# A change to a kernel

A Trainium2 kernel in Tile. Each change is traced through the code before it is run; then its result is given, and at the end why.

## The inputs

From the reference program:

~~~python
D_MODEL = 1024
BATCH = 1
SEQ = 1024
DEPTH = 2
N_MIXERS = 2
HG_HEADS = 8
HG_DK = D_MODEL // HG_HEADS
HG_DV = D_MODEL // HG_HEADS
HG_KDIM = HG_HEADS * HG_DK
HG_VDIM = HG_HEADS * HG_DV
HG_CHUNK = 64
N_HGRN = (DEPTH + 1) // 2
LRU_WIDTH = D_MODEL
LRU_BLOCKS = 4
LRU_BW = LRU_WIDTH // LRU_BLOCKS
CONV_WIDTH = 4
LRU_C = 8.0
N_LRU = DEPTH // 2
D_FF = ((8 * D_MODEL // 3 + 255) // 256) * 256
EPS = 1e-6
kernel_name = "hgrn2_rglru_interleaved_trunk"
_drawn_inputs = setup_inputs
def setup_inputs(seed: int = 0) -> dict:
    key = jax.random.key(seed)
    ks = jax.random.split(key, 24)
    f32 = jnp.float32
    D = D_MODEL
    def nrm(k, shape, fan_in):
        return jax.random.normal(k, shape, f32) * (fan_in ** -0.5)
    x = jax.random.normal(ks[0], (BATCH, SEQ, D), f32)
    norm_mix = 1.0 + 0.02 * jax.random.normal(ks[1], (DEPTH, D), f32)
    norm_ffn = 1.0 + 0.02 * jax.random.normal(ks[2], (DEPTH, D), f32)
    norm_final = 1.0 + 0.02 * jax.random.normal(ks[3], (D,), f32)
    hgrn_w_in = nrm(ks[4], (N_HGRN, D, 2 * HG_KDIM + 2 * HG_VDIM), D)
    hgrn_lb = 0.1 * jax.random.normal(ks[5], (N_HGRN + 1, HG_KDIM), f32)
    hgrn_norm = 1.0 + 0.02 * jax.random.normal(ks[6], (N_HGRN, HG_DV), f32)
    hgrn_w_out = nrm(ks[7], (N_HGRN, HG_VDIM, D), HG_VDIM)
    lru_w_in = nrm(ks[8], (N_LRU, D, 2 * LRU_WIDTH), D)
    lru_conv_w = nrm(ks[9], (N_LRU, CONV_WIDTH, LRU_WIDTH), CONV_WIDTH)
    lru_conv_b = 0.01 * jax.random.normal(ks[10], (N_LRU, LRU_WIDTH), f32)
    lru_wa = nrm(ks[11], (N_LRU, LRU_BLOCKS, LRU_BW, LRU_BW), LRU_BW)
    lru_ba = 0.01 * jax.random.normal(ks[12], (N_LRU, LRU_WIDTH), f32)
    lru_wx = nrm(ks[13], (N_LRU, LRU_BLOCKS, LRU_BW, LRU_BW), LRU_BW)
    lru_bx = 0.01 * jax.random.normal(ks[14], (N_LRU, LRU_WIDTH), f32)
    a0 = jax.random.uniform(ks[15], (N_LRU, LRU_WIDTH), f32, 0.9, 0.999)
    s = a0 ** (1.0 / LRU_C)
    lru_lambda = jnp.log(s) - jnp.log1p(-s)
    lru_w_out = nrm(ks[16], (N_LRU, LRU_WIDTH, D), LRU_WIDTH)
    ffn_w_in = nrm(ks[17], (DEPTH, D, 2 * D_FF), D)
    ffn_w_out = nrm(ks[18], (DEPTH, D_FF, D), D_FF)
    return {"x": x, "norm_mix": norm_mix, "norm_ffn": norm_ffn, "norm_final": norm_final,
            "hgrn_w_in": hgrn_w_in, "hgrn_lb": hgrn_lb, "hgrn_norm": hgrn_norm, "hgrn_w_out": hgrn_w_out,
            "lru_w_in": lru_w_in, "lru_conv_w": lru_conv_w, "lru_conv_b": lru_conv_b,
            "lru_wa": lru_wa, "lru_ba": lru_ba, "lru_wx": lru_wx, "lru_bx": lru_bx,
            "lru_lambda": lru_lambda, "lru_w_out": lru_w_out,
            "ffn_w_in": ffn_w_in, "ffn_w_out": ffn_w_out}
def setup_inputs(seed=0):
    import zlib
    import numpy as np
    out = dict(_drawn_inputs(seed))
    spreads = {}
    factors = {'norm_ffn': 2.933,
     'norm_final': 27.164,
     'hgrn_lb': 6.736,
     'hgrn_norm': 4.136,
     'lru_ba': 200.0,
     'lru_bx': 64.0,
     'lru_conv_b': 8.0,
     'lru_wa': 3.044}
    for name, (base, spread) in spreads.items():
        noise = np.random.default_rng([zlib.crc32(name.encode()), seed]).standard_normal(out[name].shape)
        drawn = base * np.exp(spread * noise) if base else spread * noise
        out[name] = __import__('jax').numpy.asarray(drawn.astype(out[name].dtype))
    for name, factor in factors.items():
        out[name] = (out[name] * factor).astype(out[name].dtype)
    return out
~~~

## The kernel

This version passes the check below. Parts that the changes do not touch are left out, as marked.

~~~python
import math
from contextlib import ExitStack
import concourse.bass as bass
import concourse.tile as tile
from concourse import mybir
from concourse.masks import make_identity
from concourse._compat import with_exitstack
F32 = mybir.dt.float32
F32R = mybir.dt.float32r
I32 = mybir.dt.int32
U8 = mybir.dt.uint8
AF = mybir.ActivationFunctionType
ALU = mybir.AluOpType
P = 128
H = 512
EPS = 1e-6
GELU_C = 0.7978845608028654
N_ST, N_OUT = 7000.0, 1500.0
BLO = "010"
DELAY = {
    "n10": (7000.0, 3000.0),
    "n11": (6400.0, 2500.0),
    "n20": (7000.0, 3000.0),
    "n21": (7000.0, 3000.0),
    "n30": (8300.0, 3650.0),
    "n31": (3900.0, 4450.0),
}
TAILS = (1, 3)
GRP = 4
LASTO = ((0, 0), None, (1, 0), None, (0, 1), (1, 1))
G_PL = 5500.0
LATE = 1
LASTC = 2
N_F, N_G = 2000.0, 2000.0
XC = 8, 0
Q1, Q2, Q3, Q4 = 4000.0, 600.0, 9000.0, 4
W_AT = (4, 6)
AHEAD = 3
NBT = 1
BT = ("F", "slab")
WL = "01000"
G_LV, G_PK, G_PU, G_PO, LAG = 1300.0, 1000.0, 1500.0, 5500.0, 1000.0
# ... lines 43 to 66 left out
):
    nc = tc.nc
    _, S, D = x.shape
    KT = D // P
    NHALF = S // H
    CPH = H // P
    DFF = ffn_w_out.shape[1]
    NH = hgrn_w_in.shape[2] // (4 * P)
    NB = lru_wa.shape[1]
    cp = ctx.enter_context(tc.tile_pool(name="const", bufs=1))
    sp = ctx.enter_context(tc.tile_pool(name="work", bufs=2))
    ps = ctx.enter_context(tc.tile_pool(name="psum", bufs=8, space=bass.MemoryType.PSUM))
    dp = ctx.enter_context(tc.tile_pool(name="spill", bufs=1, space=bass.MemoryType.DRAM))
    keep = tc.keep_in_program_order
    fix = [True]
    def ordered(f):
        def g(*args, **kwargs):
            ins = f(*args, **kwargs)
            return keep(ins) if fix[0] else ins
        return g
    tt = ordered(nc.vector.tensor_tensor)
    ts = ordered(nc.vector.tensor_scalar)
    stt = ordered(nc.vector.scalar_tensor_tensor)
# ... lines 90 to 93 left out
    BUFS = {"slab": 57, "x": 16, "raw": 6, "whi": 6, "wlo": 6, "F": 1}
    def t2k(tag, name, dtype=F32):
        return sp.tile([P, H], dtype, tag=tag, name=name, bufs=BUFS.get(tag, 2))
    def slab(name, dtype=F32):
        return t2k("slab", name, dtype)
    def psb(name):
        return ps.tile([P, H], F32, tag="p", name=name, bufs=8)
    def pe(ins):
        return keep(ins)
    ident = cp.tile([P, P], F32, name="ident")
    make_identity(nc, ident[:])
    ones = cp.tile([P, P], F32, name="ones")
    nc.vector.memset(ones[:], 1.0)
    identi = cp.tile([P, P], U8, name="identi")
    nc.vector.tensor_copy(identi[:], ident[:])
    masks = {}
    def make_mask(m):
# ... lines 111 to 125 left out
        mi = cp.tile([P, P], U8, name=f"mask{m}")
# ... lines 127 to 129 left out
    xd = {(d, half): dp.tile([P, H], F32, name=f"xd{d}_{half}") for half in range(NHALF) for d in range(KT)}
    def half_of(d, half):
        if (d, half) not in xT:
            xT[d, half] = t2k("x", f"xT{d}_{half}")
        return xT[d, half][:]
    def put_away(d, half):
        nc.sync.dma_start(xd[d, half][:], half_of(d, half))
        del xT[d, half]
    def bring_back(ds, half):
        for d in ds:
            keep(nc.sync.dma_start(half_of(d, half), xd[d, half][:]))
    xr, sq0 = {}, {}
    def load_x(half, d):
        xr[half, d] = slab(f"xr{half}_{d}")
        dma(
            xr[half, d][:].rearrange("p (c f) -> p c f", f=P),
            x[0, half * H : (half + 1) * H, d * P : (d + 1) * P].rearrange("(c p) f -> p c f", p=P),
        )
    def turn_x(half, d):
        pt = psb(f"ptx{half}_{d}")
        for i in range(CPH):
            pe(nc.tensor.transpose(pt[:, i * P : (i + 1) * P], xr[half, d][:, i * P : (i + 1) * P], ident[:]))
        return pt
    def square_x(half, d):
        sq = t2k("A" if d else "u", f"sqx{half}_{d}")
        act(sq[:], xr[half, d][:], AF.Square)
        if d:
            keep(nc.gpsimd.tensor_tensor(sq0[half][:], sq0[half][:], sq[:], ALU.add))
        else:
            sq0[half] = sq
    def factors_x(half):
        st = sp.tile([P, CPH], F32, tag="st0", name=f"st0_{half}")
        sq = sq0[half][:].rearrange("p (c f) -> p c f", f=P)
        keep(nc.vector.tensor_reduce(st[:], sq, mybir.AxisListType.X, ALU.add))
        rs = cp.tile([P, CPH], F32, name=f"rsx{half}")
        vcopy(rs[:], rsqrt(f"n0{half}", st[:], 1.0 / D, CPH))
        return rs[:]
    def split(name, src, tag="slab", lo_engine=None, kept=False):
        hi = t2k({"slab": "slab", "w": "whi"}[tag], f"hi_{name}", F32R)
        lo = t2k({"slab": "slab", "w": "wlo"}[tag], f"lo_{name}", F32R)
        act(hi[:], src, AF.Copy)
        ins = (lo_engine.tensor_tensor if lo_engine else tt)(lo[:], src, hi[:], ALU.subtract)
        if kept:
            keep(ins)
        return hi, lo
    def halves(name, src, lo_engine=None):
        hi, lo = slab(f"hi_{name}", F32R), slab(f"lo_{name}", F32R)
        act(hi[:], src, AF.Copy)
        sub = (lo_engine or nc.vector).tensor_tensor
        return (hi, lo), lambda: keep(sub(lo[:], src, hi[:], ALU.subtract))
    def load(name, src):
        raw = t2k("raw", f"raw_{name}")
        w = raw[:]
        if len(src.shape) == 3:
            w = w.rearrange("p (k f) -> p k f", k=src.shape[1])
        dma(w, src)
        return raw[:]
    def w_cols(name, w, c0, tag="w", lo_engine=None):
        src = w[:, c0 : c0 + P].rearrange("(k p) f -> p k f", p=P)
        raws = [load(f"{name}_{j}", src[:, 4 * j : 4 * j + 4, :]) for j in range(KT // 4)]
        res = []
        for j, raw in enumerate(raws):
            hi, lo = split(f"{name}_{j}", raw, tag, lo_engine)
            res += [(hi[:, k * P : (k + 1) * P], lo[:, k * P : (k + 1) * P]) for k in range(4)]
        return res
    def w_row(name, w, r, lo_engine=None, tag="w"):
        raws = [load(f"{name}_{j}", w[r : r + P, j * H : (j + 1) * H]) for j in range(D // H)]
        res = []
        for j, raw in enumerate(raws):
            hi, lo = split(f"{name}_{j}", raw, tag, lo_engine)
            res += [(hi[:, k * P : (k + 1) * P], lo[:, k * P : (k + 1) * P]) for k in range(4)]
        return res
    clock = [0.0]
    jobs, cores = [], []
    def step(c):
        try:
            c[1] = clock[0] + next(c[0])
        except StopIteration:
            (cores if c in cores else jobs).remove(c)
    def tick(ns):
        clock[0] += ns
        for c in jobs[:]:
            if c[1] <= clock[0]:
                step(c)
        for c in cores[:2]:
            if c[1] <= clock[0]:
                step(c)
    def start(gen):
        c = [gen, clock[0]]
        jobs.append(c)
        return c
    def finish(c):
        while c in jobs:
            step(c)
    def gemm(pt, ops, first=True, last=True, skip=False, ns=648):
        n = len(ops)
        for i, ((wh, wl), (xh, xl)) in enumerate(ops):
            st = (first and i == 0, last and i == n - 1)
            pe(mm(pt, wh, xh, start=st[0], stop=False, skip_group_check=skip))
            pe(mm(pt, wh, xl, start=False, stop=False, skip_group_check=skip))
            pe(mm(pt, wl, xh, start=False, stop=st[1], skip_group_check=skip))
            tick(ns)
    def rsqrt(name, src, scale, n):
        m = sp.tile([P, n], F32, tag="rs_m", name=f"rm_{name}")
        ts(m[:], src, scale, EPS, ALU.mult, ALU.add)
        yi = sp.tile([P, n], I32, tag="rs_i", name=f"ri_{name}")
        ts(yi[:], m[:].bitcast(I32), -0.5, 1597463007.0, ALU.mult, ALU.add)
        y = yi[:].bitcast(F32)
        for it in range(3):
            a = sp.tile([P, n], F32, tag="rs_a", name=f"ra_{name}_{it}")
            yn = sp.tile([P, n], F32, tag="rs_y", name=f"ry_{name}_{it}")
# ... lines 241 to 244 left out
        return y
    def norm_stats(name, half):
        acc = t2k("u", f"acc_{name}")
        act(acc[:], half_of(0, half), AF.Square)
        for d in range(1, KT):
            sq = t2k("A", f"sq_{name}_{d}")
            act(sq[:], half_of(d, half), AF.Square)
            tt(acc[:], acc[:], sq[:], ALU.add)
        yield DELAY[name][0]
        st = psb(f"st_{name}")
        for i in range(CPH):
            pe(mm(st[:, i : i + 1], acc[:, i * P : (i + 1) * P], ones[:, 0:1], start=True, stop=True))
        return rsqrt(name, st[:, :CPH], 1.0 / D, CPH)
    def row_scale(name, rs, n_bc):
        dg = sp.tile([P, CPH, P], F32, tag="slab", name=f"dg_{name}", bufs=BUFS["slab"])
        tt(
            dg[:],
            ident[:].unsqueeze(1).to_broadcast([P, CPH, P]),
            rs.unsqueeze(2).to_broadcast([P, CPH, P]),
            ALU.mult,
        )
        yield n_bc
        bc = psb(f"bc_{name}")
        for i in range(CPH):
            pe(mm(bc[:, i * P : (i + 1) * P], ones[:], dg[:, i, :], start=True, stop=True))
        return bc
    hn = {}
    def norm_half(name, wname, wi, half):
        nm = f"{name}{half}"
        rs = yield from norm_stats(nm, half)
        bc = yield from row_scale(nm, rs, DELAY[nm][1])
        hn[half] = []
        for d in range(KT):
            h = slab(f"hf_{nm}_{d}")
            stt(h[:], half_of(d, half), pc(wname, wi * KT + d), bc[:], ALU.mult, ALU.mult)
            hi, lo = split(f"hn_{nm}_{d}", h[:], lo_engine=nc.gpsimd if d % 2 else None)
            hn[half].append((hi[:], lo[:]))
            yield 0.0
    sops = {}
    def norm_strassen(name, wname, wi, half):
        nm = f"{name}{half}"
        rs = yield from norm_stats(nm, half)
        bc = yield from row_scale(nm, rs, DELAY[nm][1])
        K2 = KT // 2
        def normed(d):
            h = slab(f"hs_{nm}_{d}")
            ins = stt(h[:], half_of(d, half), pc(wname, wi * KT + d), bc[:], ALU.mult, ALU.mult)
            if half:
                keep(ins)
            put_away(d, half)
            return h
        if half == 0:
            sops["f"] = []
            for d in range(KT):
                h = normed(d)
                sops["f"].append(h)
                key = "11" if d < K2 else "21"
                sops.setdefault(key, []).append(split(f"b_{nm}_{d}", h[:], lo_engine=nc.gpsimd))
            return
        b11, b21 = sops["f"][:K2], sops["f"][K2:]
        pool = nc.gpsimd.tensor_tensor
        b12, t = [], []
        def part(key, j, src, on_pool=False):
            r, low = halves(f"{key}_{nm}_{j}", src[:], nc.gpsimd if on_pool else None)
            def end():
                low()
                sops.setdefault(key, []).append(r)
            return end
        def step_22(j):
            t.append(normed(K2 + j))
            return part("22", j, t[j])
        def step_12(j):
            b12.append(normed(j))
        def step_t3(j):
            keep(tt(t[j][:], t[j][:], b12[j][:], ALU.subtract))
            return part("t3", j, t[j])
        def step_t2(j):
            keep(tt(t[j][:], t[j][:], b11[j][:], ALU.add))
            return part("t2", j, t[j])
        low = None
        steps = [(step_22, j) for j in range(K2)]
        steps += [s for j in range(K2) for s in ((step_12, j), (step_t3, j))]
        steps += [(step_t2, j) for j in range(K2)]
        for f, j in steps:
            nxt = f(j)
            yield 0.0
            if nxt is None:
                continue
            if low:
                low()
            low = nxt
        low()
        yield 0.0
        for j in range(K2):
            pool(b11[j][:], b12[j][:], b11[j][:], ALU.subtract)
            pool(b21[j][:], t[j][:], b21[j][:], ALU.subtract)
        for key, v in (("t1", b11), ("t4", b21)):
            for j in range(K2):
                part(key, j, v[j], key == "t4")()
                yield 0.0
    def hn_ops(ws, half):
        return list(zip(ws, hn[half]))
    def add_x(d, half, po):
        xs = half_of(d, half)
        tt(xs, xs, po[:], ALU.add)
    rates = []
    def lower_bounds():
        lbm, lb0, lb1, omlb = small("lbm"), small("lb0"), small("lb1"), small("omlb")
        tt(lbm[:], pcs("lb", 0, KT), pcs("lb", KT, KT), ALU.max)
        tt(lb0[:], pcs("lb", 0, KT), lbm[:], ALU.subtract)
        tt(lb1[:], pcs("lb", KT, KT), lbm[:], ALU.subtract)
        act(lb0[:], lb0[:], AF.Exp)
        act(lb1[:], lb1[:], AF.Exp)
        tt(lb0[:], lb0[:], lb1[:], ALU.add)
        nc.vector.reciprocal(lb0[:], lb0[:])
        tt(omlb[:], lb1[:], lb0[:], ALU.mult)
        return omlb
    def hgrn(norms, after):
        w_in, w_out = hgrn_w_in[0], hgrn_w_out[0]
        KD = NH * P
        operand, side, second, factors, raws = norms
        ws0, omlb = [], []
        ats = [sp.tile([P, CPH, P], F32, tag="slab", name=f"at{i}", bufs=BUFS["slab"]) for i in range(2)]
        n_at = [0]
        state = {}
        def core(h, half, hd, qt, ft, kt, vt, sink, flags):
            nm = f"{h}_{half}"
            ct = lambda a, c: a[:, c * P : (c + 1) * P]
            at = ats[n_at[0] % 2]
            n_at[0] += 1
            lv = psb(f"lv0_{nm}")
            for c in range(CPH):
                pe(mm(ct(lv, c), ct(kt, c), ct(qt, c), start=True, stop=True))
            nc.vector.copy_predicated(
                at[:], identi[:].unsqueeze(1).to_broadcast([P, CPH, P]), lv[:].rearrange("p (c t) -> p c t", t=P)
# ... lines 380 to 460 left out
            ss = sp.tile([P, CPH], F32, tag="ss", name=f"ss_{nm}")
# ... lines 462 to 482 left out
        def drain(n=0):
            while len(cores) > n:
                step(cores[0])
        def drain_tail(n=0):
            for c in cores[: max(len(cores) - n, 0)]:
                while c in cores and not c[2]["tail"]:
                    step(c)
        def value_split(hp, j, raw, lo_engine=None):
            hi, lo = split(f"v{hp}_{j}", raw, "w", lo_engine, bool(lo_engine))
            return [(hi[:, k * 2 * P : (k + 1) * 2 * P], lo[:, k * 2 * P : (k + 1) * 2 * P]) for k in range(2)]
        def value_weights(hp):
            raws = [value_load(hp, j) for j in range(KT // 2)]
            return [w for j, raw in enumerate(raws) for w in value_split(hp, j, raw)]
        def values_out(hp, half, c2, pv):
            vt = slab(f"vt_{hp}_{half}_{c2}")
            for cc in range(2):
                q = slice(cc * 2 * P, (cc + 1) * 2 * P)
                c = 2 * c2 + cc
                act(vt[:, q], pv[:, q], AF.Copy, scale=factors.get(factors.rs, half)[:, c : c + 1])
            return vt
# ... lines 503 to 525 left out
        def values(hp, half, wv):
            vt = []
            for c2 in range(CPH // 2):
                pv = psb(f"pv_{hp}_{half}_{c2}")
                for cc in range(2):
                    t = slice((2 * c2 + cc) * P, (2 * c2 + cc + 1) * P)
                    ops = [((xh[:, t], xl[:, t]), w) for (xh, xl), w in zip(hn[half], wv)]
                    gemm(pv[:, cc * 2 * P : (cc + 1) * 2 * P], ops, ns=327)
                if c2 == 0 and hp:
                    drain_tail(1 - half)
                vt.append(values_out(hp, half, c2, pv))
            return vt
# ... lines 538 to 540 left out
            def projected(n, w, o):
                pt = psb(f"p{n}_{nm}")
                gemm(pt[:], hn_ops(w, half))
                tt(o[:], pt[:], factors.get(factors.bc, half)[:], ALU.mult)
            def silu(o, name):
                sg = t2k("A", f"sg_{name}")
                act(sg[:], o[:], AF.Sigmoid)
                tt(o[:], o[:], sg[:], ALU.mult)
                return o
# ... lines 550 to 563 left out
            def gate():
                gt = slab(f"g_{nm}")
                projected("g", wg, gt)
                if not late:
                    drain(1)
                flags["g"] = silu(gt, f"g{nm}")
# ... lines 570 to 575 left out
        def out_w(hp, j, tag="w"):
            res = []
            for h in (2 * hp, 2 * hp + 1):
                hi, lo = split(f"ho{h}_{j}", load(f"ho{h}_{j}", w_out[h * P : (h + 1) * P, j * H : (j + 1) * H]), tag, nc.gpsimd)
                res.append((hi, lo))
            return res
        def out_half(hps, j, wss, hf):
            G = H // P
# ... lines 584 to 596 left out
        def out_pair(hp, j, ws, halves=range(NHALF)):
            for hf in halves:
                out_half([hp], j, [ws], hf)
# ... lines 600 to 636 left out
        for args in last:
            out_pair(*args, [0])
        n0 = start(after(0))
        for args in last:
# ... lines 641 to 663 left out
    def lru(norms, after):
        w_in, w_out = lru_w_in[0], lru_w_out[0]
        TB = lru_wa.shape[2] // P
        W = NB * TB * P
        tails, carry = {}, {}
        nhz, ncz = rates
        def conv_half(n, half, ws):
            res = []
            for i in range(TB):
# ... lines 673 to 683 left out
                if half + 1 < NHALF:
                    tails[c] = sp.tile([P, 3], F32, tag="tail", name=f"tail_{nm}")
# ... lines 686 to 688 left out
        def conv_w(n):
            return [w_cols(f"u{n * TB + i}", w_in, W + (n * TB + i) * P, "w", nc.gpsimd) for i in range(TB)]
        def gelu_w(c, tag="w"):
            return w_cols(f"y{c}", w_in, c * P, tag, nc.gpsimd)
        def gelu2(c, half, wy):
            nm = f"{c}_{half}"
            py = psb(f"py_{nm}")
            gemm(py[:], hn_ops(wy, half))
            y2 = slab(f"y2_{nm}")
            act(y2[:], py[:], AF.Square, scale=math.sqrt(0.044715))
            stt(y2[:], y2[:], 1.0, py[:], ALU.add, ALU.mult)
            act(y2[:], y2[:], AF.Tanh, scale=GELU_C)
            stt(y2[:], y2[:], 1.0, py[:], ALU.add, ALU.mult)
            return y2
        def recur(n, ucs, y2s, res, hold):
# ... lines 704 to 707 left out
            for half in range(NHALF):
# ... lines 709 to 735 left out
                for i in range(TB):
# ... lines 737 to 747 left out
                    if half + 1 < NHALF:
                        carry[c] = sp.tile([P, 1], F32, tag="carry", name=f"carry_{nm}")
# ... lines 750 to 754 left out
        def mixed(n, i, half, y2s, res, hold):
            y2 = y2s[i, half]
            stt(y2[:], hold[i, half][:], 0.5, y2[:], ALU.mult, ALU.mult)
            res[i, half] = split(f"my{n * TB + i}_{half}", y2[:])
        def project(n, my, ws, halves=range(NHALF)):
            for d in range(KT):
                for hf in halves:
                    po = psb(f"po_l{n}_{d}_{hf}")
                    ms = [my[i, hf] for i in range(len(ws))]
                    gemm(po[:], [(w[d], (m[0][:], m[1][:])) for w, m in zip(ws, ms)])
                    add_x(d, hf, po)
        def project_w(n, tag="w"):
            return [w_row(f"lo{n}_{i}", w_out, (n * TB + i) * P, nc.gpsimd, tag) for i in range(TB)]
# ... lines 768 to 821 left out
        for d0 in range(0, KT, GRP):
            pos = [psb(f"po_l_{d0 + i}_1") for i in range(GRP)]
            for part, m, w in ((0, prev, ws), (1, my, wl)):
                for i in range(GRP):
                    ops = [(wt[d0 + i], (m[k, 1][0][:], m[k, 1][1][:])) for k, wt in enumerate(w)]
                    gemm(pos[i][:], ops, part == 0, part == 1, True)
            for i in range(GRP):
                add_x(d0 + i, 1, pos[i])
        return [n0, start(after(1))]
    def ffn(l, norms, after):
        w_in, w_out = ffn_w_in[l], ffn_w_out[l]
        NF = DFF // P
        K2 = KT // 2
        add = nc.gpsimd.tensor_tensor
        spilled = lambda n: [dp.tile([P, H], F32, name=f"{n}d{l}_{j}") for j in range(NF // 2)]
        hd = {k: spilled(f"h{k}") for k in ("b11", "b21", "b22", "t1", "t2", "t3", "t4")}
        wd = {k: spilled(f"w{k}") for k in ("s1", "s2", "s3", "s4")}
        def products(pts, name, srcs, op, first=True, w_lo=None):
            ws = [split(f"{name}_{i}", src, "w", w_lo) for i, src in enumerate(srcs)]
            for k in range(K2):
                q = slice(k * P, (k + 1) * P)
                while len(sops.get(op, ())) <= k:
                    step(norms[1])
                for pt, (hi, lo) in zip(pts, ws):
                    xh, xl = sops[op][k]
                    gemm(pt[:], [((hi[:, q], lo[:, q]), (xh[:], xl[:]))], first and k == 0, True, True)
        def product(pt, name, src, op, first=True):
            products([pt], name, [src], op, first)
        def quarter(f, up, j):
            src = w_in[j * D // 2 : (j + 1) * D // 2, up * DFF + f * P : up * DFF + (f + 1) * P]
            return load(f"fi{l}_{f}_{up}_{j}", src.rearrange("(k p) f -> p k f", p=P))
        def begin(f, c11=None):
            nm = f"{l}_{f}"
            c11 = c11 or t2k("x", f"c11_{nm}")
            a11, a12 = quarter(f, 0, 0), quarter(f, 0, 1)
            pa, pb = psb(f"pa_{nm}"), psb(f"pb_{nm}")
            w_lo = nc.gpsimd if f < 3 and BLO[f] == "1" else None
            products([pa], f"a11_{nm}", [a11], "11", True, w_lo)
            products([pb], f"a12_{nm}", [a12], "21", True, w_lo)
            act(c11[:], pa[:], AF.Copy)
            tt(c11[:], c11[:], pb[:], ALU.add)
            act(c11[:], c11[:], AF.Silu)
            return a11, a12, pa, c11
        def sums(f, a11, a12):
            a21, a22 = quarter(f, 1, 0), quarter(f, 1, 1)
            s1, s2 = t2k("D", f"s1_{l}_{f}")[:], t2k("E", f"s2_{l}_{f}")[:]
            add(s1, a21, a22, ALU.add)
            add(s2, s1, a11, ALU.subtract)
            add(a12, a12, s2, ALU.subtract)
            add(a11, a11, a21, ALU.subtract)
            return s1, s2, a11, a12, a22
        hidden, later = {}, []
        def spill(where, t):
            nc.sync.dma_start(where[:], t)
        def store(f, half, t):
            key = f"b{f % 2 + 1}{2 - half}"
            hidden[f, half] = t
            if key != "b12":
                spill(hd[key][f // 2], t[:])
            if (f ^ 1, half ^ 1) in hidden and len([k for k in hidden if k[0] // 2 == f // 2]) == 4:
                later.append((x_sums, f // 2))
        def x_sums(j):
            b12, b11, b22, b21 = [hidden.pop((f, half))[:] for f in (2 * j, 2 * j + 1) for half in range(2)]
            add(b11, b12, b11, ALU.subtract)
            spill(hd["t1"][j], b11)
            add(b12, b22, b12, ALU.subtract)
            spill(hd["t3"][j], b12)
            add(b22, b22, b11, ALU.subtract)
            spill(hd["t2"][j], b22)
            add(b21, b21, b22, ALU.subtract)
            spill(hd["t4"][j], b21)
        def w_sums(j):
            a = {}
            for r in range(2):
                for c in range(2):
                    a[r, c] = t2k("x", f"da{l}_{j}_{r}{c}")
                    src = w_out[(2 * j + c) * P : (2 * j + c + 1) * P, r * H : (r + 1) * H]
                    nc.sync.dma_start(a[r, c][:], src)
            a11, a12, a21, a22 = [a[k][:] for k in ((0, 0), (0, 1), (1, 0), (1, 1))]
            add(a22, a21, a22, ALU.add)
            spill(wd["s1"][j], a22)
            add(a21, a11, a21, ALU.subtract)
            spill(wd["s3"][j], a21)
            add(a11, a22, a11, ALU.subtract)
            spill(wd["s2"][j], a11)
            add(a12, a12, a11, ALU.subtract)
            spill(wd["s4"][j], a12)
        def sums_due():
            while later:
                f, j = later.pop(0)
                f(j)
        def rest(f, a11, a12, pa, c11, then=None):
            nm = f"{l}_{f}"
            s1, s2, s3, s4, a22 = sums(f, a11, a12)
            if then:
                then()
            pc_, pd = psb(f"pc_{nm}"), psb(f"pd_{nm}")
            product(pa, f"s2_{nm}", s2, "t2", False)
            sums_due()
            u2 = t2k("x", f"u2_{nm}")
            act(u2[:], pa[:], AF.Copy)
            product(pc_, f"s1_{nm}", s1, "t1")
            product(pa, f"s3_{nm}", s3, "t3", False)
            u3 = t2k("u", f"u3_{nm}")
            act(u3[:], pa[:], AF.Copy)
            c22 = t2k("u", f"c22_{nm}")
            tt(c22[:], u3[:], pc_[:], ALU.add)
            product(pd, f"a22_{nm}", a22, "t4")
            tt(u3[:], u3[:], pd[:], ALU.subtract)
            tt(c11[:], c11[:], u3[:], ALU.mult)
            store(f, 0, c11)
            product(pc_, f"s4_{nm}", s4, "22", False)
            tt(u2[:], u2[:], pc_[:], ALU.add)
            act(u2[:], u2[:], AF.Silu)
            tt(u2[:], u2[:], c22[:], ALU.mult)
            store(f, 1, u2)
        def rest_pair(begun):
            F2 = range(len(begun))
            ss = [sums(f, *begun[f][:2]) for f in F2]
            banks = lambda n: [psb(f"{n}_{l}_{f}") for f in F2]
            col = lambda i: [t[i] for t in ss]
            p3, p7 = banks("p3"), banks("p7")
            products(p3, f"s4_{l}", col(3), "22", True, WLO[0])
            products(p7, f"s3_{l}", col(2), "t3", True, WLO[1])
            pas = [b[2] for b in begun]
            products(pas, f"s2_{l}", col(1), "t2", False, WLO[2])
            u2, u3 = [], []
            for f in F2:
                u2.append(t2k("x", f"u2_{l}_{f}"))
                u3.append(t2k("u", f"u3_{l}_{f}"))
                act(u2[f][:], pas[f][:], AF.Copy)
                tt(u3[f][:], u2[f][:], p7[f][:], ALU.add)
                tt(u2[f][:], u2[f][:], p3[f][:], ALU.add)
            p5, p4 = banks("p5"), banks("p4")
            products(p5, f"s1_{l}", col(0), "t1", True, WLO[3])
            for f in F2:
                tt(u2[f][:], u2[f][:], p5[f][:], ALU.add)
                act(u2[f][:], u2[f][:], AF.Silu)
                c22 = t2k("x", f"c22_{l}_{f}")
                tt(c22[:], u3[f][:], p5[f][:], ALU.add)
                tt(c22[:], c22[:], u2[f][:], ALU.mult)
                store(f, 1, c22)
            products(p4, f"a22_{l}", col(4), "t4", True, WLO[4])
            for f in F2:
                c11 = begun[f][3]
                tt(u3[f][:], u3[f][:], p4[f][:], ALU.subtract)
                tt(c11[:], c11[:], u3[f][:], ALU.mult)
                store(f, 0, c11)
        NJ, DG, TAIL = NF // 2, KT // 2, TAILS[l]
        sub, plus = ALU.subtract, ALU.add
        def fetch(name, src, tag="slab"):
            t = t2k(tag, f"ld_{name}")
            keep(nc.sync.dma_start(t[:], src))
            return t[:]
        def w_part(name, f, cols, tag="raw"):
            return fetch(name, w_out[f * P : (f + 1) * P, cols * H : (cols + 1) * H], tag)
        def pair(name, wsrc, xsrc, w_lo, tag):
            w = split(f"w{name}", wsrc, tag, w_lo)
            return w, split(f"x{name}", xsrc)
        def mul(pt, ops, first=False, tiles=range(DG), c=slice(0, H)):
            (wh, wl), (xh, xl) = ops
            for i in tiles:
                q = slice(i * P, (i + 1) * P)
                gemm(pt[i][:, c], [((wh[:, q], wl[:, q]), (xh[:, c], xl[:, c]))], first, True, True, c_ns(c))
        def c_ns(c):
            return 648.0 * (c.stop - c.start) / H
        def loads(r, j):
            nm = f"{l}_{r}_{j}"
            top, bot = 2 * j, 2 * j + 1
            if r == 0:
                tags = ("x", "x") if j < 2 else ("raw", "raw") if j < 3 else ("raw", "slab")
                a11, b11 = w_part(f"a11{nm}", top, 0, tags[0]), fetch(f"b11{nm}", hd["b11"][j][:], tags[1])
                return a11, b11, w_part(f"a12{nm}", bot, 0, tags[0]), fetch(f"b21{nm}", hd["b21"][j][:], tags[1])
            if r == 3:
                return w_part(f"a22{nm}", bot, 1), fetch(f"t4{nm}", hd["t4"][j][:])
            keys = (("s2", "t2"), ("s1", "t1")) if r == 1 else (("s3", "t3"), ("s4", "b22"))
            return [fetch(f"{k}{nm}", d[k][j][:], t) for ks in keys for k, d, t in zip(ks, (wd, hd), ("raw", "slab"))]
        def items(n, r, j, ld):
            nm = f"{l}_{r}_{j}"
            tag = "w" if r == 0 and j < 2 else "slab"
            first = pair(f"1{nm}", ld[0], ld[1], None if n < 4 else nc.gpsimd, tag)
            return first, pair(f"2{nm}", ld[2], ld[3], None, tag) if len(ld) > 2 else None
        def close_a(r):
            for i in range(DG):
                d, half = [(i, 1), (i, 0), (DG + i, 0), (DG + i, 1)][r]
                add_x(d, half, pa[i])
        def close_b(r):
            for i in range(DG):
                d, half = [(i, 1), (DG + i, 0), (i, 0)][r]
                add_x(d, half, pb[i])
        seq = [(r, j) for r in range(4) for j in range(NJ)]
        lds, its = {}, {}
        backs = {(0, 6): [(0, 1)], (1, 6): [(0, 0), (DG, 0)], (3, 4): [(DG, 1)]}
        def ahead(n, n_ld):
            if n in lds and n not in its:
                its[n] = items(n, *seq[n], lds[n])
            for m in range(n + 1, min(n + n_ld + 1, len(seq))):
                if m not in lds:
                    for d, half in backs.get(seq[m], ()):
                        bring_back(range(d, d + DG), half)
                    lds[m] = loads(*seq[m])
        WLO = [nc.gpsimd if c == "1" else None for c in WL]
        finish(norms[0])
        ex = [t2k(BT[i], f"c11_{l}_{2 + i}") for i in range(NBT)]
        begun = [begin(0), begin(1)] + [begin(2 + i, ex[i]) for i in range(NBT)]
        finish(norms[1])
        rest_pair(begun[:2])
        for f in range(2, 2 + NBT):
            rest(f, quarter(f, 0, 0), quarter(f, 0, 1), *begun[f][2:])
        made = []
        for f in range(2 + NBT, NF - 1):
            if f % 2 or f in (4, 8):
                later.append((w_sums, len(made)))
                made.append(f)
            rest(f, *begin(f))
        b0 = begin(NF - 1)
        for n in range(2):
            lds[n] = loads(*seq[n])
        rest(NF - 1, *b0, lambda: lds.update({2: loads(*seq[2])}))
        for n in range(2):
            its[n] = items(n, *seq[n], lds[n])
        sops.clear()
        pa, pb = [[psb(f"p{n}_{l}_{i}") for i in range(DG)] for n in "ab"]
        res = []
        late = None
        for n, (r, j) in enumerate(seq):
# ... lines 1048 to 1053 left out
            if n < len(seq) - TAIL:
                mul(pa, ia, n == 0)
            elif n == len(seq) - 1:
                NC = CPH // LASTC if l else CPH
                if l:
                    final_squares(1, range(DG), 0, CPH)
                for c0 in range(0, CPH, NC):
                    c = slice(c0 * P, (c0 + NC) * P)
                    for i in range(DG):
                        for m in range(TAIL):
                            mul(pa, its[n - TAIL + 1 + m][0], tiles=[i], c=c)
                        if l:
                            xs = half_of(DG + i, 1)[:, c]
                            tt(xs, xs, pa[i][:, c], ALU.add)
                    if l:
                        res.append(start(after(1, c0, NC, DG)))
            if late:
                rb, jb, ops = late
                mul(pb, ops, rb < 2 and jb == 0)
                if jb == NJ - 1:
                    close_b(rb)
                    if rb == 2:
                        res.append(start(after(0)))
            late = ib and (r, j, ib)
            if j == NJ - 1 and (l == 0 or r < 3):
                close_a(r)
        return res if l else res + [start(after(1))]
    accs = {}
    def final_squares(half, ds, c0, n):
        q = slice(c0 * P, (c0 + n) * P)
        if half not in accs:
            accs[half] = t2k("u", f"accf{half}")
        acc = accs[half][:, q]
        for d in ds:
            xs = half_of(d, half)[:, q]
            if d == 0:
                act(acc, xs, AF.Square)
            else:
                sq = t2k("A", f"sqf{half}_{d}_{c0}")[:, : n * P]
                act(sq, xs, AF.Square)
                if d == KT - 1:
                    accs[half, c0] = sq
                else:
                    tt(acc, acc, sq, ALU.add)
        for d in ds:
            xs = half_of(d, half)[:, q]
            act(xs, xs, AF.Copy, scale=pc("fin", d))
    def final(half, c0=0, n=CPH, first=0):
        nm = f"fin{half}_{c0}"
        final_squares(half, range(first, KT), c0, n)
# ... lines 1104 to 1110 left out
        rs = rsqrt(nm, st[:, :n], 1.0 / D, n)
# ... lines 1112 to 1147 left out
    mix = cp.tile([P, 2 * KT], F32, name="mix")
    nrows = sum(v.shape[0] for _, v in vecs)
    prm = cp.tile([P, nrows], F32, name="prm")
    col = {"mix": 0}
    def load_rows():
        r0 = 0
        for name, v in vecs:
            dma(rows[r0 : r0 + v.shape[0], :], v)
            col[name] = r0
            r0 += v.shape[0]
    def turn_rows(o, src, n):
        pt = psb("prm_ps")
        pe(nc.tensor.transpose(pt[:, :n], src[:n, :], ident[:n, :n]))
        vcopy(o[:, :n], pt[:, :n])
    def pc(name, i):
        t = mix if name == "mix" else prm
        return t[:, col[name] + i : col[name] + i + 1]
    def pcs(name, i, n):
        return prm[:, col[name] + i : col[name] + i + n]
    def small(name, n=KT):
        return cp.tile([P, n], F32, name=name)
    def value_load(hp, j):
        src = hgrn_w_in[0][:, 2 * NH * P + hp * 2 * P : 2 * NH * P + (hp + 1) * 2 * P]
        return load(f"v{hp}_{j}", src.rearrange("(k p) f -> p k f", p=P)[:, 2 * j : 2 * j + 2, :])
    class factors:
        rs, bc, job = {}, {}, None
        @staticmethod
        def get(which, half):
            while half not in which:
                step(factors.job)
            return which[half]
    hn.update({0: [], 1: []})
    def operand(half, d):
        pt = turn_x(half, d)
        hi, lo = slab(f"hi_x{half}_{d}", F32R), slab(f"lo_x{half}_{d}", F32R)
        act(hi[:], pt[:], AF.Copy, scale=pc("mix", d))
        stt(lo[:], pt[:], pc("mix", d), hi[:], ALU.mult, ALU.subtract)
        if d % 8 < XC[half]:
            vcopy(half_of(d, half), pt[:])
        else:
            act(half_of(d, half), pt[:], AF.Copy)
        hn[half].append((hi[:], lo[:]))
    def scales(half, n_bc):
        factors.rs[half] = factors_x(half)
        bc = yield from row_scale(f"n0{half}", factors.rs[half], n_bc)
        factors.bc[half] = slab(f"bc0_{half}")
        act(factors.bc[half][:], bc[:], AF.Copy)
    first_scales = scales(0, 0.0)
    def side(k):
        if k < 4:
            square_x(0, 2 * k)
            square_x(0, 2 * k + 1)
        else:
            square_x(1, 2 * k - 8)
            square_x(1, 2 * k - 7)
        if k == 5:
            next(first_scales)
    def second():
        yield Q1
        next(first_scales, None)
        turn_rows(prm, rows, nrows)
        for d in range(KT):
            operand(1, d)
            yield Q2
            if d == Q4:
                last = scales(1, 0.0)
                next(last)
        yield Q3
        next(last, None)
# ... lines 1217 to 1231 left out
_INS = [
# ... lines 1233 to 1236 left out
_OUTS = [((1, 1024, 1024), "float32")]
def kernel(**inputs):
# ... lines 1239 to 1244 left out
    arrays, args = {}, []
    for name in _INS:
        a = _np.ascontiguousarray(inputs[name])
        arrays[f"in_{name}_dram"] = a
        args.append(nc.dram_tensor(f"in_{name}_dram", a.shape, _mybir.dt.from_np(a.dtype), kind="ExternalInput").ap())
    for i, (shape, dtype) in enumerate(_OUTS):
        dt = _mybir.dt.from_np(_np.dtype(dtype))
        args.append(nc.dram_tensor(f"out_{i}_dram", shape, dt, kind="ExternalOutput").ap())
# ... lines 1253 to 1257 left out
~~~

## The check

Each version is built for the chip and then run in the instruction-level simulator with its race detector on. The run must end, and the outputs must be finite and agree with the reference within bounds. A version can fail by a data race, a semaphore race, a deadlock, NaN or inf, wrong values, a read of memory that it has not written, or a refusal by the build. The simulator fills memory that was never written with NaN and refuses most reads of bytes that still belong to an earlier tile. Tile gives a tile its slot at its first write; tiles of one tag take their slots in the order in which the code first writes them, while other ready work may be reordered; a deadlock over slots is found when the kernel is built. The race detector takes semaphore waits and drains, with what follows from them, as order. Queue order serves between TensorE's matmuls and transposes, except in the row-tile case below; on another engine it does not order a compute instruction's write after an earlier compute instruction's read, whatever the distance. It also counts as data races, when nothing orders them, two engines on one PSUM bank and 32-partition quadrant, reads included; two matmuls from different row tiles of one tiling mode into one bank and quadrant; and two Pool instructions in which different Q7 cores both read or both write the same 16 partitions, the cores being counted from each operand's start partition. A wait on an engine's compute instruction covers its earlier compute instructions. Most reads of SBUF or PSUM bytes last written under another tensor's name are refused, padding included.

## Change 1, to the kernel above

~~~diff
--- before.py
+++ after.py
@@ -18,12 +18,12 @@
 N_ST, N_OUT = 7000.0, 1500.0
 BLO = "010"
 DELAY = {
-    "n10": (7000.0, 3000.0),
-    "n11": (6400.0, 2500.0),
+    "n10": (16000.0, 4000.0),
+    "n11": (34000.0, 4000.0),
     "n20": (7000.0, 3000.0),
     "n21": (7000.0, 3000.0),
-    "n30": (8300.0, 3650.0),
-    "n31": (3900.0, 4450.0),
+    "n30": (16000.0, 4000.0),
+    "n31": (34000.0, 4000.0),
 }
 TAILS = (1, 3)
 GRP = 4
@@ -281,67 +281,75 @@
             hn[half].append((hi[:], lo[:]))
             yield 0.0
     sops = {}
+    rowf, rowjobs = {}, {}
+    def row_factor(half):
+        while half not in rowf:
+            step(rowjobs[half])
+        return rowf[half][:]
+    def row_factors(nm, half):
+        rs = yield from norm_stats(nm, half)
+        bc = yield from row_scale(nm, rs, DELAY[nm][1])
+        rowf[half] = t2k("B", f"bcs_{nm}")
+        act(rowf[half][:], bc[:], AF.Copy)
     def norm_strassen(name, wname, wi, half):
         nm = f"{name}{half}"
-        rs = yield from norm_stats(nm, half)
-        bc = yield from row_scale(nm, rs, DELAY[nm][1])
         K2 = KT // 2
-        def normed(d):
+        def scaled(d):
             h = slab(f"hs_{nm}_{d}")
-            ins = stt(h[:], half_of(d, half), pc(wname, wi * KT + d), bc[:], ALU.mult, ALU.mult)
-            if half:
-                keep(ins)
-            put_away(d, half)
+            act(h[:], half_of(d, half), AF.Copy, scale=pc(wname, wi * KT + d))
             return h
+        def stats():
+            rowjobs[half] = start(row_factors(nm, half))
+            step(rowjobs[half])
+            for d in range(KT):
+                put_away(d, half)
         if half == 0:
+            rowf.clear()
             sops["f"] = []
             for d in range(KT):
-                h = normed(d)
+                h = scaled(d)
                 sops["f"].append(h)
                 key = "11" if d < K2 else "21"
                 sops.setdefault(key, []).append(split(f"b_{nm}_{d}", h[:], lo_engine=nc.gpsimd))
+            stats()
             return
+            yield
         b11, b21 = sops["f"][:K2], sops["f"][K2:]
-        pool = nc.gpsimd.tensor_tensor
-        b12, t = [], []
+        b12, b22 = [], []
+        pool = lambda *args: keep(nc.gpsimd.tensor_tensor(*args))
         def part(key, j, src, on_pool=False):
             r, low = halves(f"{key}_{nm}_{j}", src[:], nc.gpsimd if on_pool else None)
             def end():
                 low()
                 sops.setdefault(key, []).append(r)
             return end
+        def step_t1(j):
+            b12.append(scaled(j))
+            pool(b11[j][:], b12[j][:], b11[j][:], ALU.subtract)
+            return part("t1", j, b11[j])
         def step_22(j):
-            t.append(normed(K2 + j))
-            return part("22", j, t[j])
-        def step_12(j):
-            b12.append(normed(j))
+            b22.append(scaled(K2 + j))
+            return part("22", j, b22[j])
+        def step_t2(j):
+            keep(tt(b11[j][:], b22[j][:], b11[j][:], ALU.subtract))
+            pool(b12[j][:], b22[j][:], b12[j][:], ALU.subtract)
+            return part("t2", j, b11[j])
         def step_t3(j):
-            keep(tt(t[j][:], t[j][:], b12[j][:], ALU.subtract))
-            return part("t3", j, t[j])
-        def step_t2(j):
-            keep(tt(t[j][:], t[j][:], b11[j][:], ALU.add))
-            return part("t2", j, t[j])
+            if j == 0:
+                stats()
+            return part("t3", j, b12[j])
+        def step_t4(j):
+            pool(b21[j][:], b11[j][:], b21[j][:], ALU.subtract)
+            return part("t4", j, b21[j], True)
         low = None
-        steps = [(step_22, j) for j in range(K2)]
-        steps += [s for j in range(K2) for s in ((step_12, j), (step_t3, j))]
-        steps += [(step_t2, j) for j in range(K2)]
-        for f, j in steps:
-            nxt = f(j)
-            yield 0.0
-            if nxt is None:
-                continue
-            if low:
-                low()
-            low = nxt
+        for f in (step_t1, step_22, step_t2, step_t3, step_t4):
+            for j in range(K2):
+                nxt = f(j)
+                yield 0.0
+                if low:
+                    low()
+                low = nxt
         low()
-        yield 0.0
-        for j in range(K2):
-            pool(b11[j][:], b12[j][:], b11[j][:], ALU.subtract)
-            pool(b21[j][:], t[j][:], b21[j][:], ALU.subtract)
-        for key, v in (("t1", b11), ("t4", b21)):
-            for j in range(K2):
-                part(key, j, v[j], key == "t4")()
-                yield 0.0
     def hn_ops(ws, half):
         return list(zip(ws, hn[half]))
     def add_x(d, half, po):
@@ -850,7 +858,7 @@
         def quarter(f, up, j):
             src = w_in[j * D // 2 : (j + 1) * D // 2, up * DFF + f * P : up * DFF + (f + 1) * P]
             return load(f"fi{l}_{f}_{up}_{j}", src.rearrange("(k p) f -> p k f", p=P))
-        def begin(f, c11=None):
+        def begin(f, c11=None, saved=False):
             nm = f"{l}_{f}"
             c11 = c11 or t2k("x", f"c11_{nm}")
             a11, a12 = quarter(f, 0, 0), quarter(f, 0, 1)
@@ -858,10 +866,13 @@
             w_lo = nc.gpsimd if f < 3 and BLO[f] == "1" else None
             products([pa], f"a11_{nm}", [a11], "11", True, w_lo)
             products([pb], f"a12_{nm}", [a12], "21", True, w_lo)
-            act(c11[:], pa[:], AF.Copy)
-            tt(c11[:], c11[:], pb[:], ALU.add)
+            p1 = t2k("x", f"p1_{nm}") if saved else None
+            first = p1 or c11
+            act(first[:], pa[:], AF.Copy)
+            tt(c11[:], first[:], pb[:], ALU.add)
+            tt(c11[:], c11[:], row_factor(0), ALU.mult)
             act(c11[:], c11[:], AF.Silu)
-            return a11, a12, pa, c11
+            return a11, a12, p1 or pa, c11
         def sums(f, a11, a12):
             a21, a22 = quarter(f, 1, 0), quarter(f, 1, 1)
             s1, s2 = t2k("D", f"s1_{l}_{f}")[:], t2k("E", f"s2_{l}_{f}")[:]
@@ -910,20 +921,26 @@
             while later:
                 f, j = later.pop(0)
                 f(j)
-        def rest(f, a11, a12, pa, c11, then=None):
+        def rest(f, a11, a12, pa, c11, then=None, saved=False):
             nm = f"{l}_{f}"
+            p1, pa = (pa, psb(f"pe_{nm}")) if saved else (None, pa)
+            def evict(o):
+                if p1:
+                    tt(o[:], p1[:], pa[:], ALU.add)
+                else:
+                    act(o[:], pa[:], AF.Copy)
             s1, s2, s3, s4, a22 = sums(f, a11, a12)
             if then:
                 then()
             pc_, pd = psb(f"pc_{nm}"), psb(f"pd_{nm}")
-            product(pa, f"s2_{nm}", s2, "t2", False)
+            product(pa, f"s2_{nm}", s2, "t2", saved)
             sums_due()
             u2 = t2k("x", f"u2_{nm}")
-            act(u2[:], pa[:], AF.Copy)
+            evict(u2)
             product(pc_, f"s1_{nm}", s1, "t1")
             product(pa, f"s3_{nm}", s3, "t3", False)
             u3 = t2k("u", f"u3_{nm}")
-            act(u3[:], pa[:], AF.Copy)
+            evict(u3)
             c22 = t2k("u", f"c22_{nm}")
             tt(c22[:], u3[:], pc_[:], ALU.add)
             product(pd, f"a22_{nm}", a22, "t4")
@@ -932,6 +949,7 @@
             store(f, 0, c11)
             product(pc_, f"s4_{nm}", s4, "22", False)
             tt(u2[:], u2[:], pc_[:], ALU.add)
+            tt(u2[:], u2[:], row_factor(1), ALU.mult)
             act(u2[:], u2[:], AF.Silu)
             tt(u2[:], u2[:], c22[:], ALU.mult)
             store(f, 1, u2)
@@ -940,33 +958,35 @@
             ss = [sums(f, *begun[f][:2]) for f in F2]
             banks = lambda n: [psb(f"{n}_{l}_{f}") for f in F2]
             col = lambda i: [t[i] for t in ss]
-            p3, p7 = banks("p3"), banks("p7")
-            products(p3, f"s4_{l}", col(3), "22", True, WLO[0])
-            products(p7, f"s3_{l}", col(2), "t3", True, WLO[1])
             pas = [b[2] for b in begun]
+            p5, p3 = banks("p5"), banks("p3")
+            products(p5, f"s1_{l}", col(0), "t1", True, WLO[0])
+            products(p3, f"s4_{l}", col(3), "22", True, WLO[1])
             products(pas, f"s2_{l}", col(1), "t2", False, WLO[2])
-            u2, u3 = [], []
+            u2, u5, c12 = [], [], []
             for f in F2:
-                u2.append(t2k("x", f"u2_{l}_{f}"))
-                u3.append(t2k("u", f"u3_{l}_{f}"))
+                for ts_, n in ((u2, "u2"), (u5, "u5"), (c12, "c12")):
+                    ts_.append(t2k("x", f"{n}_{l}_{f}"))
                 act(u2[f][:], pas[f][:], AF.Copy)
-                tt(u3[f][:], u2[f][:], p7[f][:], ALU.add)
-                tt(u2[f][:], u2[f][:], p3[f][:], ALU.add)
-            p5, p4 = banks("p5"), banks("p4")
-            products(p5, f"s1_{l}", col(0), "t1", True, WLO[3])
+                tt(u5[f][:], u2[f][:], p5[f][:], ALU.add)
+                tt(c12[f][:], u5[f][:], p3[f][:], ALU.add)
+            p7 = banks("p7")
+            products(p7, f"s3_{l}", col(2), "t3", True, WLO[3])
             for f in F2:
-                tt(u2[f][:], u2[f][:], p5[f][:], ALU.add)
-                act(u2[f][:], u2[f][:], AF.Silu)
-                c22 = t2k("x", f"c22_{l}_{f}")
-                tt(c22[:], u3[f][:], p5[f][:], ALU.add)
-                tt(c22[:], c22[:], u2[f][:], ALU.mult)
-                store(f, 1, c22)
+                tt(u2[f][:], u2[f][:], p7[f][:], ALU.add)
+                tt(u5[f][:], u5[f][:], p7[f][:], ALU.add)
+            p4 = banks("p4")
             products(p4, f"a22_{l}", col(4), "t4", True, WLO[4])
             for f in F2:
+                tt(u2[f][:], u2[f][:], p4[f][:], ALU.subtract)
                 c11 = begun[f][3]
-                tt(u3[f][:], u3[f][:], p4[f][:], ALU.subtract)
-                tt(c11[:], c11[:], u3[f][:], ALU.mult)
+                tt(c11[:], c11[:], u2[f][:], ALU.mult)
                 store(f, 0, c11)
+            for f in F2:
+                tt(c12[f][:], c12[f][:], row_factor(1), ALU.mult)
+                act(c12[f][:], c12[f][:], AF.Silu)
+                tt(c12[f][:], c12[f][:], u5[f][:], ALU.mult)
+                store(f, 1, c12[f])
         NJ, DG, TAIL = NF // 2, KT // 2, TAILS[l]
         sub, plus = ALU.subtract, ALU.add
         def fetch(name, src, tag="slab"):
@@ -1001,14 +1021,19 @@
             tag = "w" if r == 0 and j < 2 else "slab"
             first = pair(f"1{nm}", ld[0], ld[1], None if n < 4 else nc.gpsimd, tag)
             return first, pair(f"2{nm}", ld[2], ld[3], None, tag) if len(ld) > 2 else None
+        def close(name, d, half, pt, c=slice(0, H)):
+            y = t2k("D" if d % 2 else "E", f"y{name}{l}_{d}_{half}_{c.start}")
+            tt(y[:, c], pt[:, c], row_factor(half)[:, c], ALU.mult)
+            xs = half_of(d, half)[:, c]
+            tt(xs, xs, y[:, c], ALU.add)
         def close_a(r):
             for i in range(DG):
                 d, half = [(i, 1), (i, 0), (DG + i, 0), (DG + i, 1)][r]
-                add_x(d, half, pa[i])
+                close("a", d, half, pa[i])
         def close_b(r):
             for i in range(DG):
                 d, half = [(i, 1), (DG + i, 0), (i, 0)][r]
-                add_x(d, half, pb[i])
+                close("b", d, half, pb[i])
         seq = [(r, j) for r in range(4) for j in range(NJ)]
         lds, its = {}, {}
         backs = {(0, 6): [(0, 1)], (1, 6): [(0, 0), (DG, 0)], (3, 4): [(DG, 1)]}
@@ -1023,11 +1048,11 @@
         WLO = [nc.gpsimd if c == "1" else None for c in WL]
         finish(norms[0])
         ex = [t2k(BT[i], f"c11_{l}_{2 + i}") for i in range(NBT)]
-        begun = [begin(0), begin(1)] + [begin(2 + i, ex[i]) for i in range(NBT)]
+        begun = [begin(0), begin(1)] + [begin(2 + i, ex[i], True) for i in range(NBT)]
         finish(norms[1])
         rest_pair(begun[:2])
         for f in range(2, 2 + NBT):
-            rest(f, quarter(f, 0, 0), quarter(f, 0, 1), *begun[f][2:])
+            rest(f, quarter(f, 0, 0), quarter(f, 0, 1), *begun[f][2:], saved=True)
         made = []
         for f in range(2 + NBT, NF - 1):
             if f % 2 or f in (4, 8):
@@ -1063,8 +1088,7 @@
                         for m in range(TAIL):
                             mul(pa, its[n - TAIL + 1 + m][0], tiles=[i], c=c)
                         if l:
-                            xs = half_of(DG + i, 1)[:, c]
-                            tt(xs, xs, pa[i][:, c], ALU.add)
+                            close("a", DG + i, 1, pa[i], c)
                     if l:
                         res.append(start(after(1, c0, NC, DG)))
             if late:
~~~

### Trace

1. The hunks, in order.
 - `DELAY`: the first values of n10, n11, n30, n31 grow.
 - `norm_strassen`: the row factor becomes a side job (`row_factors`, tag "B"). `scaled` writes x·w only, x tiles (tag "x") are put away in `stats`, and the order is now t1, 22, t2, t3, t4 in slabs.
 - `begin`: optional `p1` in tag "x", and a multiply by `row_factor(0)`.
 - `rest`: `saved` with a fresh bank `pe`, and a multiply by `row_factor(1)`.
 - `rest_pair`: product order s1, s4, s2, s3, a22 instead of s4, s3, s2, s1, a22, with temporaries in "x".
 - `close`: scales PSUM into D/E and adds to x.
 - Call sites: `saved=True`, and the last close of layer 1.

2. Algebra of the deferred factor. Each token's factor lies along the free axis. Gates C11 and C12 are multiplied before `AF.Silu`; the up values stay unscaled. The down projection is linear per token, and `close` multiplies by `row_factor(half)` of the output's half. Each factor is applied once, so the values agree.

3. Strassen operands. `step_t1`: b11 = b12−b11 = t1. `step_t2`: b11 = b22−t1 = t2, and b12 = b22−b12 = t3. `step_t4`: b21 = t2−b21 = t4. Does a delayed `low()` read a changed tile? `low` of t1_3 runs after step_22(0), before step_t2(0). `low` of 22_3 reads b22, never rewritten. Closed by the order of the loop.

4. `rest_pair` values. u2 = M1+M6, u5 = u2+M5, c12 = u5+M3. Then u2+M7−M4 = C21 and u5+M7 = C22. In the saved `rest`, `pe` starts with t2's product and `evict` adds p1, giving M1+M6 and then M1+M6+M7. Correct.

5. Slabs, 57. Before half 1, 24 are live (8 h, 16 splits). After t1: 36. After 22: 48. After t2, with b22 released: 52. After t3: 56. In t4 each step frees b11_j, takes hi, takes lo (57), then frees b21_j. Does `dg` collide? Half 1's stats come at about tick 13 of `begin`, and 34000/648 is about 52 ticks, so it lands near tick 66. `rest_pair` makes 5×8 ticks after 24, so `row_factor(1)` forces it at tick 64, with 56 live: 57. Half 0's is needed at tick 8. It fits.

6. Tag "u", 2 slots. `acc` of half 1 is held until the forced job in `rest_pair`, which now uses no "u". `rest(2)` needs two and comes afterwards. Closed by `row_factor(1)`.

7. Tag "x", 16 slots. Half 0's eight are put away before `begin(0)`. c11_0, c11_1 and p1_2 take 3, and the six of `rest_pair` make 9, after half 1 is put away too. Closed. PSUM: pas 2, p5 2, p3 2, plus one for st or bc, is 7 of 8.

8. Tag "raw", 6 slots, against the new product order. `begin(0)` and `begin(1)` hold a11_0, a12_0, a11_1, a12_1, all read again by `sums`. `begin(2)` takes two more (6) and releases them after its splits. In `ss = [sums(f, *begun[f][:2]) for f in F2]`:
 - sums(0) loads a21_0 and a22_0: 6. Its `add(a11, a11, a21, ALU.subtract)` is the last use of a21_0: 5 remain (a11_0 as s3, a12_0 as s4, a22_0, a11_1, a12_1).
 - sums(1) loads a21_1: 6. It then loads a22_1, a seventh.
 So a22_1 must wait for one of the six to be released.

9. Which release can come? a21_1 is read by `add(s1, a21, a22, ALU.add)`, which itself needs a22_1. a11_1 and a12_1 need s2_1, hence s1_1. That leaves a12_0 (s4_0), a11_0 (s3_0) and a22_0, all last read by the splits in `products`.

10. How does the count of seven agree with the passing code? There the first call was `products(p3, f"s4_{l}", col(3), "22", ...)`. Its first split reads s4_0 = a12_0, which needs only sums(0). Its hi and lo free a12_0's slot, a22_1 loads, s1_1 and s4_1 follow. The order of products resolved the excess.

11. The new order begins with `products(p5, f"s1_{l}", col(0), "t1", True, WLO[0])`. `ws = [split(...) for i, src ...]` splits s1_0, then s1_1. s1_0 lies in tag "D", so its split frees no raw slot. s1_1's split needs s1_1 = a21_1 + a22_1, and a22_1 has no slot. The splits of s4_0, s3_0 and a22_0 all stand later in the code.

12. Could the scheduler move s4_0's split ahead? Whether `act` is kept in order is in the lines left out. It need not be known: `split` with tag "w" takes `hi` from "whi", and tiles of one tag are first written in code order. hi of s4_0 comes after hi of s1_1 in "whi", and likewise s3_0 and a22_0. A free whi slot does not change that order.

13. Cycle: raw slot for a22_1 → release of a12_0 (or a11_0, a22_0) → its split → whi order after s1_1's hi → s1_1 → a22_1. The pool additions of sums(1) cannot break it, since all follow s1_1. Nor can `x_sums` or `w_sums`, which use "x" tiles. The cycle stands in layer 0 already.

14. Remaining places. `close` writes and reads the same slice of y, so no unwritten bytes are read, and each multiply has one PSUM input. `rowf.clear()` runs in the lru tail, after the closes of layer 0. Tag "B" may be new, 4 KiB; the total cannot be formed from the printed lines, nor can other uses of "B" in left-out lines be judged.

15. Weighing: arithmetic, slabs, banks and x slots close. The "raw" cycle of steps 8 to 13 depends on no timing and is met when slots are assigned at build. The forecast is a deadlock over slots in the first `rest_pair`; an overflow from tag "B" is only possible.

Verdict before the run: it deadlocks (chance of passing: 6 in 100).

### Result

The version deadlocked.

~~~text
DeadlockException: Deadlock detected!
Tile raw_fi0_1_1_1_6445 (needed by I-6446, InstDMACopy from kernel.py::84) is waiting for a slot of tag 'raw' of pool 'work' (bufs=6); all of that tag's slots are held by raw_fi0_0_0_0_6155, raw_fi0_0_0_1_6157, raw_fi0_0_1_1_6435, raw_fi0_1_0_0_6255, raw_fi0_1_0_1_6257, raw_fi0_1_1_0_6443.
If the tiles on a line above must be live at the same time, raise bufs= for their tag or give some of them another tag.
  line 1277, in kernel: with _tile.TileContext(nc) as tc:
~~~

## Trying a fix

Steps 8 to 13 found this fault: `raw_fi0_1_1_1_6445` is a22_1, the seventh "raw" tile, and the six holders are a11_0, a12_0, a22_0, a11_1, a12_1 and a21_1. A repair must let s4_0's split precede s1_1's; swapping two calls needs no extra slot.

~~~diff
--- before.py
+++ after.py
@@ -961,6 +961,6 @@
             pas = [b[2] for b in begun]
             p5, p3 = banks("p5"), banks("p3")
-            products(p5, f"s1_{l}", col(0), "t1", True, WLO[0])
-            products(p3, f"s4_{l}", col(3), "22", True, WLO[1])
+            products(p3, f"s4_{l}", col(3), "22", True, WLO[0])
+            products(p5, f"s1_{l}", col(0), "t1", True, WLO[1])
             products(pas, f"s2_{l}", col(1), "t2", False, WLO[2])
             u2, u5, c12 = [], [], []
~~~

s4_0 needs only the tiles of sums(0). Its hi and lo release a12_0, so a22_1 loads and s1_1 and s4_1 follow. Both products use their own banks, and `finish(norms[1])` has already prepared their operands, so no sum changes. Six accumulating banks remain. The slab peak stays at 57 of 57. The open risks are tag "B" in left-out code, its space, and the earlier slabs in the mixer tails. Chance of passing: 66 in 100.

The patched version passed the check.

The pass confirms that s4_0's split before s1_1's frees the slot; the patched version was not run on a chip. The patch cures the fault and adds no slot. The try's "must" is too strict: the split of s3_0 or of a22_0 ahead of s1_1's, or a seventh "raw" slot if the memory has room for it, would also break this cycle. It gives up one part of the change, s1 as the first product of `rest_pair`. The suffixes `WLO[0]` and `WLO[1]` stay by position, so the Pool's lo subtraction moves from s4 to s1; no run tested that alone. No other printed place needs mending.

## Why change 1 failed

The rule that decides is the check's: tiles of one tag are first written in the order in which the code writes them, so a later split cannot pass an earlier one in "whi". The same two `sums` calls stood in the passing kernel, with the same seven raw tiles on six slots. They were protected there by the first product, `products(p3, f"s4_{l}", col(3), "22", True, WLO[0])`, whose first split needs nothing from the second call.

On a chip. The build stops while the instructions are being ordered, so no program exists and nothing reaches a chip.

The trace in hindsight. The forecast was right, and steps 8 to 13 decided it. Step 12 met a left-out line, whether `act` is kept in order, and rested on the first-write order of "whi" instead. Step 14 left tag "B" open; the patched version keeps `t2k("B", ...)` and passes, so its space and its other uses allow it there. That pass also fits the findings of steps 5 to 7, which saw room in the slabs, "u", "x" and PSUM.

To carry over. When a change reorders products whose operands are prepared together under a full tag, count the tiles held at the last load and ask whether every split that could free a slot now stands behind one that needs that load, since later splits in the same tag cannot go ahead of it; one that stands in front is enough when a single slot is missing.
